# A change to a kernel

A Trainium2 kernel in raw Bass. Each change is traced through the code before it is run; then its result is given, and at the end why.

## The inputs

From the reference program:

~~~python
D_MODEL = 1024
BATCH = 1
SEQ = 256
DEPTH = 1
HEAD_DIM = 64
N_Q_HEADS = D_MODEL // HEAD_DIM
N_KV_HEADS = N_Q_HEADS // 8
WINDOW = 128
ROPE_THETA = 10000.0
ATTN_WIDTH = N_Q_HEADS * HEAD_DIM
KV_WIDTH = N_KV_HEADS * HEAD_DIM
POOL_WINDOWS = (2, 4, 8, 16)
POOL_WIDTH = D_MODEL // 2
POOL_GROUP = POOL_WIDTH // len(POOL_WINDOWS)
N_BRANCHES = 2
IN_WIDTH = ATTN_WIDTH + 2 * KV_WIDTH + POOL_WIDTH + N_BRANCHES * D_MODEL
IN_SPLITS = (ATTN_WIDTH, ATTN_WIDTH + KV_WIDTH, ATTN_WIDTH + 2 * KV_WIDTH,
             ATTN_WIDTH + 2 * KV_WIDTH + POOL_WIDTH)
N_EXPERTS = 32
TOP_K = 4
D_FF = D_MODEL
SWIGLU_LIMIT = 7.0
SWIGLU_ALPHA = 1.702
MOE_BLOCK = 256
RMS_EPS = 1e-5
MAX_POS_OFFSET = 1024
kernel_name = 'hybrid_swa_sink_pool_moe_block'
_drawn_inputs = setup_inputs
def setup_inputs(seed: int = 0) -> dict:
    key = jax.random.key(seed)
    ks = jax.random.split(key, 24)
    f32 = jnp.float32
    L = DEPTH
    def nrm(k, shape, scale):
        return jax.random.normal(k, shape, f32) * scale
    x = nrm(ks[0], (BATCH, SEQ, D_MODEL), 1.0)
    offsets = jax.random.randint(ks[1], (BATCH, 1), 0, MAX_POS_OFFSET, dtype=jnp.int32)
    positions = offsets + jnp.arange(SEQ, dtype=jnp.int32)[None, :]
    return {
        'x': x,
        'positions': positions,
        'norm_mix_g': 1.0 + nrm(ks[2], (L, D_MODEL), 0.02),
        'w_in': nrm(ks[3], (L, D_MODEL, IN_WIDTH), D_MODEL ** -0.5),
        'b_in': nrm(ks[4], (L, IN_WIDTH), 0.02),
        'attn_sinks': nrm(ks[5], (L, N_Q_HEADS), 0.5),
        'w_o_attn': nrm(ks[6], (L, ATTN_WIDTH, D_MODEL), ATTN_WIDTH ** -0.5),
        'b_o_attn': nrm(ks[7], (L, D_MODEL), 0.02),
        'w_pool_mix': nrm(ks[8], (L, len(POOL_WINDOWS), POOL_GROUP, POOL_GROUP), POOL_GROUP ** -0.5),
        'pool_scale': 1.0 + nrm(ks[9], (L, POOL_WIDTH), 0.02),
        'w_pool_up': nrm(ks[10], (L, POOL_WIDTH, D_MODEL), POOL_WIDTH ** -0.5),
        'w_out': nrm(ks[11], (L, D_MODEL, D_MODEL), D_MODEL ** -0.5),
        'norm_ffn_g': 1.0 + nrm(ks[12], (L, D_MODEL), 0.02),
        'w_router': nrm(ks[13], (L, D_MODEL, N_EXPERTS), D_MODEL ** -0.5),
        'b_router': nrm(ks[14], (L, N_EXPERTS), 0.01),
        'w_gate': nrm(ks[15], (L, N_EXPERTS, D_MODEL, D_FF), D_MODEL ** -0.5),
        'b_gate': nrm(ks[16], (L, N_EXPERTS, D_FF), 0.02),
        'w_up': nrm(ks[17], (L, N_EXPERTS, D_MODEL, D_FF), D_MODEL ** -0.5),
        'b_up': nrm(ks[18], (L, N_EXPERTS, D_FF), 0.02),
        'w_down': nrm(ks[19], (L, N_EXPERTS, D_FF, D_MODEL), D_FF ** -0.5),
        'b_down': nrm(ks[20], (L, N_EXPERTS, D_MODEL), 0.02),
        'norm_final_g': 1.0 + nrm(ks[21], (D_MODEL,), 0.02),
    }
def setup_inputs(seed=0):
    import zlib
    import numpy as np
    out = dict(_drawn_inputs(seed))
    spreads = {}
    factors = {'attn_sinks': 3.992, 'b_gate': 6.766, 'b_up': 8.0, 'b_down': 6.384, 'norm_final_g': 2.747}
    for name, (base, spread) in spreads.items():
        noise = np.random.default_rng([zlib.crc32(name.encode()), seed]).standard_normal(out[name].shape)
        drawn = base * np.exp(spread * noise) if base else spread * noise
        out[name] = jnp.asarray(drawn.astype(out[name].dtype))
    for name, factor in factors.items():
        out[name] = (out[name] * factor).astype(out[name].dtype)
    return out
~~~

## The kernel

This version passes the check below. Parts that the changes do not touch are left out, as marked.

~~~python
from contextlib import ExitStack
import concourse.bass as bass
from concourse import mybir
D = 1024
S = 256
P = 128
NT = S // P
KT = D // P
HALF = 512
NH = D // HALF
DH = 64
NQ = D // DH
NKV = NQ // 8
NPAIR = NQ // 2
ROT = DH // 2
KVW = NKV * DH
# ... lines 17 to 23 left out
NE = 32
TOPK = 4
CAP = 64
# ... lines 27 to 31 left out
RING = 12
BONUS = 7
CH_KT = 2
BPARTS = 3
CONST_COLS = {}
_at = 0
for _name, _width in (("ident", P), ("upper", P), ("slot_no", CAP), ("bias_sel", NE), ("entry_no", OVER),
                      ("upper32", NE), ("expert_no", 2), ("inv_freq", ROT), ("mask", 2 * P),
                      ("band", NG * 3 * P)):
    CONST_COLS[_name] = (_at, _at + _width)
    _at += _width
CONST_W = _at
def hybrid_block(nc, x, positions, norm_mix_g, w_in, b_in, attn_sinks, w_o_attn, b_o_attn, w_pool_mix,
# ... lines 45 to 50 stand in the diff
    ACT = mybir.ActivationFunctionType
    AX = mybir.AxisListType
    ctx = ExitStack()
    with ctx:
        def sb(name, shape, dt=f32):
            return ctx.enter_context(nc.sbuf_tensor(name, shape, dt))
        def sem(name):
            return ctx.enter_context(nc.semaphore(name))
        ring = sb("ring", [P, RING * CH_KT * D])
# ... lines 60 to 64 left out
        hT = sb("hT", [P, KT, S])
        h = sb("h", [P, NT, D])
        zq = sb("zq", [P, NT, D])
        zg = sb("zg", [P, 2, NT, D])
# ... lines 69 to 92 left out
        def cst(name, rows=P):
# ... lines 94 to 105 left out
        bias3 = kT[:, :, :, :].rearrange("p a b s -> p (a b s)").bitcast(bf16)[0:BPARTS * NE, :]
        b_dn = kpad[0:NE, :, :, :].rearrange("p a b s -> p (a b s)")
        stage = soft[0:BPARTS * NE, 0:2 * D].rearrange("p (b n) -> p b n", b=2)
        attnT = zq[:, :, :].rearrange("p t (k s) -> p (t k) s", s=S)
        pooledT = h[:, 0, :].rearrange("p (g s) -> p g s", s=S)
        mixedT = h[:, 1, :].rearrange("p (g s) -> p g s", s=S)
        pool_g = qT[:, :, :].rearrange("p (t k) s -> p t (k s)", t=NT)
# ... lines 113 to 142 left out
        bank = [ctx.enter_context(nc.psum_tensor(f"bank{n}", [P, HALF], f32)) for n in range(8)]
        G, U, Y, M = bank[0:2], bank[2:4], bank[4:6], bank[6:8]
        cols = {"kv": (D, D + 2 * KVW), "q0": (0, HALF), "q1": (HALF, D),
                "u": (D + 2 * KVW, D + 2 * KVW + POOLW)}
        g0 = IN_W - 2 * D
        for n in range(4):
            cols[f"g{n}"] = (g0 + n * HALF, g0 + (n + 1) * HALF)
# ... lines 150 to 156 stand in the diff
        def in_chunk(m):
            a, b = cols[order[m]]
            return place(m)[:, 0:KT * (b - a)].rearrange("p (k n) -> p k n", k=KT)
# ... lines 160 to 165 stand in the diff
            return n, ring[:, n * CH_KT * D:(n + 1) * CH_KT * D].rearrange("p (k n) -> p k n", k=CH_KT)
        mask_at = CONST_COLS["mask"][0]
        bonus_places = [m.rearrange("p (k n) -> p k n", k=CH_KT) for m in (
            zq[:, :, :].rearrange("p t d -> p (t d)"), zg[:, 1, :, :].rearrange("p t d -> p (t d)"),
            soft[:, 0:CH_KT * D], const_wmix[:, mask_at:mask_at + CH_KT * D], bias_zkv[:, :],
            zu_qT[:, 0:CH_KT * D], hT[:, :, :].rearrange("p k s -> p (k s)"))]
        B_ZQ, B_ZG, B_SOFT, B_CONST, B_ZKV, B_ZU, B_HT = range(BONUS)
        x_loaded = [sem(f"x_loaded{t}") for t in range(NT)]
        ident_loaded, small_loaded, wsmall_loaded = sem("ident_loaded"), sem("small_loaded"), sem("wsmall_loaded")
        g_mix_loaded, g_ffn_loaded, g_final_loaded = sem("g_mix_loaded"), sem("g_ffn_loaded"), sem("g_final_loaded")
        mix_loaded = [sem(f"mix_loaded{n}") for n in range(PLACES)]
        chunk_loaded = [sem(f"chunk_loaded{n}") for n in range(RING)]
        bonus_loaded = [sem(f"bonus_loaded{n}") for n in range(BONUS)]
        chunks_used = sem("chunks_used")
        bo_loaded, stage_loaded, bdn_loaded = sem("bo_loaded"), sem("stage_loaded"), sem("bdn_loaded")
        ones_ready, kpad_zeroed = sem("ones_ready"), sem("kpad_zeroed")
        bias3_ready = sem("bias3_ready")
# ... lines 183 to 188 stand in the diff
        kt_done, kt_copied, qt_done, qt_copied = sem("kt_done"), sem("kt_copied"), sem("qt_done"), sem("qt_copied")
        pooled_done, pooled_copied, mixed_done, mixed_copied = (
            sem("pooled_done"), sem("pooled_copied"), sem("mixed_done"), sem("mixed_copied"))
        score_done, masked, max_ready, exp_done, probs_ready = (
            sem("score_done"), sem("masked"), sem("max_ready"), sem("exp_done"), sem("probs_ready"))
# ... lines 194 to 201 stand in the diff
        top_ready, rexp_done, sel_ready, rank_done = (
            sem("top_ready"), sem("rexp_done"), sem("sel_ready"), sem("rank_done"))
        tabs_ready, cols_done, cols_ready, pos_done, oh_ready, over_done, over_ready = (
            sem("tabs_ready"), sem("cols_done"), sem("cols_ready"), sem("pos_done"), sem("oh_ready"),
            sem("over_done"), sem("over_ready"))
        pick_ready, pickw_ready, bsel_ready = sem("pick_ready"), sem("pickw_ready"), sem("bsel_ready")
        gathered, xgt_copied = sem("gathered"), sem("xgt_copied")
        gm_ready, sig_ready, um_ready, prod_ready, a_ready = (
            sem("gm_ready"), sem("sig_ready"), sem("um_ready"), sem("prod_ready"), sem("a_ready"))
        at_done, at_copied, back_done, back_copied = (
            sem("at_done"), sem("at_copied"), sem("back_done"), sem("back_copied"))
        y_copied, comb_done, comb_banks_free = (
            sem("y_copied"), sem("comb_done"), sem("comb_banks_free"))
        fin_sq, fin_root, fin_ms, fin_ready, stored = (
            sem("fin_sq"), sem("fin_root"), sem("fin_ms"), sem("fin_ready"), sem("stored"))
        def mixer_chunk_used(m):
            if m < NIN:
                return z_done, NT * (m + 1)
            if m == POOL_UP:
                return yp_done, NT * NH
            if m < WOUT:
                return ya_done, NT * (m - WO + 1)
            return out_proj_done, NT * (m - WOUT + 1)
        block = ctx.enter_context(nc.Block())
        UNITS = [(n, hp) for n in range(NT) for hp in range(NPAIR)]
        NU = len(UNITS)
        @block.sync
        def _(sp):
            for t in range(NT):
                sp.dma_start(resid[:, t, :], x[0, t * P:(t + 1) * P, :]).then_inc(x_loaded[t], 16)
                if t == 0:
                    sp.dma_start(gvec[:, :], norm_mix_g.to_broadcast([P, D])).then_inc(g_mix_loaded, 16)
            sp.dma_start(const[:, 0:P], consts[:, 0:P]).then_inc(ident_loaded, 16)
            def load_mixer(m):
                if m >= PLACES:
                    sp.wait_ge(*mixer_chunk_used(m - PLACES))
                if m < NIN:
                    a, b = cols[order[m]]
                    if m >= 3:
                        sp.wait_ge(z_ready, NT * (m - 2))
                    sp.dma_start(bias_in[:, m % 3, 0:b - a],
                                 b_in[:, a:b].to_broadcast([P, b - a])).then_inc(mix_loaded[m % PLACES], 16)
                    sp.dma_start(in_chunk(m), w_in[0, :, a:b].rearrange("(k p) n -> p k n", p=P)) \
                        .then_inc(mix_loaded[m % PLACES], 16)
                elif m == POOL_UP:
                    sp.dma_start(pool_up_sb, w_pool_up[0].rearrange("(k p) n -> p k n", p=P)) \
                        .then_inc(mix_loaded[m % PLACES], 16)
                else:
                    src, hh = (w_o_attn, m - WO) if m < WOUT else (w_out, m - WOUT)
                    sp.dma_start(half_chunk(m), src[0, :, hh * HALF:(hh + 1) * HALF]
                                 .rearrange("(k p) n -> p k n", p=P)).then_inc(mix_loaded[m % PLACES], 16)
            load_mixer(0)
            with nc.allow_non_contiguous_dma(reason="a few hundred words"):
                sp.dma_start(pos_i[:, :], positions[0].rearrange("(t p) -> p t", p=P)).then_inc(small_loaded, 16)
                sp.dma_start(pscale, pool_scale[0].rearrange("(g p) -> p g", p=P)).then_inc(small_loaded, 16)
            load_mixer(1)
            sp.dma_start(const[:, P:], consts[:, P:]).then_inc(small_loaded, 16)
            sp.dma_start(sinks, attn_sinks.to_broadcast([P, NQ])).then_inc(small_loaded, 16)
            sp.dma_start(b_rt, b_router.to_broadcast([P, NE])).then_inc(small_loaded, 16)
            load_mixer(2)
            sp.dma_start(wmix[:, :, :], w_pool_mix[0].rearrange("g c d -> c g d")).then_inc(wsmall_loaded, 16)
            sp.dma_start(w_rt[:, :, :], w_router[0].rearrange("(k p) e -> p k e", p=P)).then_inc(wsmall_loaded, 16)
# ... lines 264 to 266 left out
            def load_chunk(j, expert_a, expert_b, early=False, bonus=None):
                which, piece_no, side = j // 8, j % 8 // 2, j % 2
                e = (expert_a, expert_b)[side]
                n, dst = chunk_place(j, early)
                signal = chunk_loaded[n]
                if bonus is not None:
                    dst, signal = bonus_places[bonus], bonus_loaded[bonus]
                rows = slice(piece_no * CH_KT * P, (piece_no + 1) * CH_KT * P)
                sp.dma_start(dst, matrices[which][0, bass.ds(e, 1), rows, :]
                             .rearrange("o (k p) n -> p (o k) n", p=P)).then_inc(signal, 16)
            def chunk_free(count):
                sp.wait_ge(chunks_used, count)
                sp.nop(nofuse=True)
# ... lines 280 to 305 stand in the diff
                chunk_free(j - RING - BONUS + 1)
                load_chunk(j, 0, 1)
            for j in range(BONUS):
                chunk_free(CHUNKS + j - RING - BONUS + 1)
                load_chunk(j, 2, 3)
            with sp.Fori(1, PAIRS - 1) as i:
# ... lines 312 to 320 left out
            sp.wait_ge(over_ready, 1)
# ... lines 322 to 330 left out
            for t in range(NT):
                sp.wait_ge(fin_ready, t + 1)
                sp.dma_start(out[0, t * P:(t + 1) * P, :], h[:, t, :]).then_inc(stored, 16)
            sp.wait_ge(stored, 16 * NT)
        @block.tensor
        def _(pe):
            mm = nc.tensor.matmul
            ident = cst("ident")
            def transposes(dst, srcs, identity=ident):
# ... lines 340 to 349 stand in the diff
                for q in range(2):
                    transposes(bank[4 + 2 * t + q], [h[:, t, (4 * q + n) * P:(4 * q + n + 1) * P] for n in range(4)]) \
                        .then_inc(ht_done, 1)
            def project(m, t, kts=range(KT)):
                a, b = cols[order[m]]
                for k in kts:
# ... lines 356 to 373 stand in the diff
            project_all(3)
            pe.wait_ge(z_ready, NT * 4)
            pe.wait_ge(small_loaded, 16 * 5)
            band = cst("band").rearrange("p (g n) -> p g n", g=NG)
            for g in range(NG):
                dst = bank[6 + g // 2][:, (g % 2) * S:(g % 2 + 1) * S]
                mm(dst[:, 0:P], zu[:, 0, g * P:(g + 1) * P], band[:, g, 0:P], start=True, stop=True)
# ... lines 381 to 389 left out
            pe.wait_ge(qrot_ready, 1)
            pe.wait_ge(kt_copied, 2)
            for q in range(4):
                if q < 2:
                    dst = bank[4 + q]
                else:
                    pe.wait_ge(mixed_copied, NG if q == 2 else NG)
                    dst = bank[4 + q]
# ... lines 398 to 417 left out
            def outputs(s):
# ... lines 419 to 421 left out
                if s >= 1:
                    pe.wait_ge(o_copied, s)
                for k in range(n + 1):
                    for par in range(2):
                        last = mm(bank[7][DH * par:DH * (par + 1), (s % 4) * P:(s % 4 + 1) * P],
# ... lines 427 to 429 left out
                last.then_inc(pv_done, 1)
            for s in range(NU + 3):
# ... lines 432 to 435 left out
                for m, t, k in todo[s * per_step:(s + 1) * per_step]:
# ... lines 437 to 439 left out
                    last = project(m, t, [k])
                    if k == KT - 1:
                        last.then_inc(z_done, 1)
                if s >= 3:
                    outputs(s - 3)
            mix_arrived(POOL_UP)
            pe.wait_ge(z_ready, NT * NIN)
            for t in range(NT):
                for hh in range(NH):
                    for g in range(NG):
# ... lines 450 to 476 stand in the diff
                    transposes(bank[2 * t + q], [h[:, t, (4 * q + n) * P:(4 * q + n + 1) * P] for n in range(4)]) \
                        .then_inc(h2t_done, 1)
            for t in range(NT):
                pe.wait_ge(h2t_copied, 2 * t + 2)
                for k in range(KT):
                    last = mm(bank[4 + t][0:NE, 0:P], w_rt[:, k, :], hT[:, k, t * P:(t + 1) * P],
                              start=(k == 0), stop=(k == KT - 1))
                last.then_inc(logits_done, 1)
# ... lines 485 to 492 left out
            for t in range(NT):
                last = mm(bank[4][0:NE, 0:CAP], sel_bf[:, t, :], ones_bf[:, 0:CAP], start=(t == 0), stop=(t == NT - 1))
            last.then_inc(rank_done, 1)
            def gather(first=False):
                for k in range(KT):
                    for t in range(NT):
                        last = mm(M[k // 4][:, (k % 4) * P:(k % 4 + 1) * P], h[:, t, k * P:(k + 1) * P],
                                  pick[:, t, :, :], start=(t == 0), stop=(t == NT - 1))
                    if k % 4 == 3:
                        last.then_inc(gathered, 1)
            def overflow_places():
# ... lines 504 to 506 left out
                mm(bank[5][0:1, 32:33], ones_f[:, 0:1], over_n, start=True, stop=True).then_inc(pos_done, 1)
# ... lines 508 to 520 left out
            for q in range(2):
                for t in range(NT):
                    last = nc.tensor.transpose(bank[4][0:NE, (2 * q + t) * P:(2 * q + t + 1) * P],
                                               (rank_tab, comb_tab)[q][:, t, 0:NE], ident)
            last.then_inc(cols_done, 1)
            pe.wait_ge(bias3_ready, 2)
            def expert_pair(i, first=False):
                def weights(j):
# ... lines 529 to 531 left out
                    n, src = chunk_place(j, early=first and j < RING)
# ... lines 533 to 535 left out
                def layer(which, dst, lhs, after=None):
                    for c in range(4):
# ... lines 538 to 540 left out
                        for k in range(CH_KT):
                            kt = c * CH_KT + k
                            for hh in range(NH):
                                for side, w in ((0, wa), (1, wb)):
                                    last = mm(dst[hh][side * CAP:(side + 1) * CAP, :],
# ... lines 546 to 568 left out
                for hh in range(NH):
# ... lines 570 to 572 left out
                    if hh == 0:
                        pe.wait_ge(pickw_ready, i + 1)
                        for t in range(NT):
                            last = nc.tensor.transpose(
                                U[0][:, t * P:(t + 1) * P],
                                pickw[:, t, :, :].rearrange("p x s -> p (x s)"), ident)
                        last.then_inc(back_done, 1)
# ... lines 580 to 586 left out
                for t in range(NT):
                    for hh in range(NH):
                        sl = slice(hh * HALF, (hh + 1) * HALF)
                        if t == 0:
                            pe.wait_ge(y_copied, i * 2 + hh + 1)
                        last = mm((M, U)[t][hh][:, :], back[:, t * P:(t + 1) * P], y_sb[:, sl],
                                  start=True, stop=not first)
                        if first:
                            last = mm((M, U)[t][hh][:, :], rank_cols[:, 1, t * P:(t + 1) * P], b_dn[:, sl],
                                      start=False, stop=True)
                        last.then_inc(comb_done, 1)
# ... lines 598 to 606 left out
        def _(act):
            def copy(dst, src):
                return nc.scalar.activation(dst, src, ACT.Copy)
            nc.scalar.preload_act_table(ACT.Sqrt)
            for t in range(NT):
                act.wait_ge(x_loaded[t], 16)
                nc.scalar.activation(h[:, t, :], resid[:, t, :], ACT.Square, accum_out=ssq[:, t:t + 1]) \
# ... lines 614 to 631 stand in the diff
                     bank[6 + q][:, :].rearrange("p (g s) -> p g s", g=2)).then_inc(pooled_copied, 1)
            for g in range(NG):
                act.wait_ge(mixed_done, g // 2 * 2 + 2)
                nc.scalar.activation(mixedT[:, g, :], bank[6 + g // 2][:, (g % 2) * S:(g % 2 + 1) * S],
# ... lines 636 to 641 left out
            def exps(s):
# ... lines 643 to 645 left out
                for par in range(2):
                    sl = probs[:, s % 3, par * keys:(par + 1) * keys]
# ... lines 648 to 650 left out
            def pt_copy(s):
# ... lines 652 to 655 left out
                copy(pT[:, s % 2, 0:2 * P * (n + 1)], bank[6][:, 0:2 * P * (n + 1)]).then_inc(pt_copied, 1)
            def o_copy(s):
                n, hp = UNITS[s]
                act.wait_ge(pv_done, s + 1)
                copy(attnT[:, hp, n * P:(n + 1) * P], bank[7][:, (s % 4) * P:(s % 4 + 1) * P]).then_inc(o_copied, 1)
            for s in range(NU + 3):
                if s < NU:
                    exps(s)
                if 2 <= s < NU + 2:
# ... lines 665 to 679 stand in the diff
                    .then_inc(sq_done, 1)
                act.wait_ge(ms_ready, NT + t + 1)
                nc.scalar.activation(rms[:, t:t + 1], ms[:, t:t + 1], ACT.Sqrt).then_inc(root_done, 1)
            for q in range(4):
                act.wait_ge(h2t_done, q + 1)
                copy(hT[:, 4 * (q % 2):4 * (q % 2) + 4, (q // 2) * P:(q // 2 + 1) * P],
                     bank[q][:, :].rearrange("p (k s) -> p k s", k=4)).then_inc(h2t_copied, 1)
            for t in range(NT):
                act.wait_ge(logits_done, t + 1)
                copy(lgT[:, t, :], bank[4 + t][0:NE, 0:P]).then_inc(logits_copied, 1)
# ... lines 690 to 699 left out
            def expert_pair(i):
# ... lines 701 to 705 left out
                for hh in range(NH):
# ... lines 707 to 709 left out
                    if hh == 0:
                        act.wait_ge(back_done, i + 1)
                        copy(back[:, :], U[0][:, 0:S]).then_inc(back_copied, 1)
                act.wait_ge(chunks_used, i * CHUNKS + CHUNKS)
                for hh in range(NH):
                    copy(y_sb[:, hh * HALF:(hh + 1) * HALF], Y[hh][:, :]).then_inc(y_copied, 1)
# ... lines 716 to 732 left out
        def _(dve):
            v = nc.vector
            seq = [0]
            def link(ins):
                seq[0] += 1
                ins.then_inc(dve_seq, 1)
                dve.wait_ge(dve_seq, seq[0])
            def norm(t, n, ready):
                dve.wait_ge(sq_done, n)
                v.tensor_scalar(ms[:, t:t + 1], ssq[:, t:t + 1], 1.0 / D, EPS, ALU.mult, ALU.add) \
                    .then_inc(ms_ready, 1)
                dve.wait_ge(root_done, n)
# ... lines 745 to 753 stand in the diff
                link(v.tensor_scalar(ang[:, t, :], cst("inv_freq"), posf[:, t:t + 1], None, ALU.mult))
            MAGIC = 12582912.0
            link(v.tensor_scalar(rk, ang, 0.15915494309189535, MAGIC, ALU.mult, ALU.add))
            link(v.tensor_scalar(rk, rk, MAGIC, None, ALU.subtract))
            for part in (6.28125, 0.0019350051879882812, 3.0199159819305583e-07):
                link(v.scalar_tensor_tensor(ang, rk, -part, ang, ALU.mult, ALU.add))
# ... lines 760 to 762 left out
            v.tensor_scalar(rk, rk, 1.5707963267948966, None, ALU.add).then_inc(ang_ready, 1)
# ... lines 764 to 767 left out
            def take_z(m, t):
                dve.wait_ge(z_done, NT * m + t + 1)
                a, b = cols[order[m]]
                v.tensor_tensor(z_dst[order[m]](t), bank[2 * (m % 2) + t][:, 0:b - a], bias_in[:, m % 3, 0:b - a],
                                ALU.add).then_inc(z_ready, 1)
            def rope(src, heads, dst, t):
                def wide(table):
                    return table[:, t, None, :].to_broadcast([P, 2 * heads, ROT])
                s4 = src.rearrange("p (a r) -> p a r", r=ROT)
                sn = tmp[:, 0:heads * DH]
                link(v.tensor_tensor(sn.rearrange("p (a r) -> p a r", r=ROT), s4, wide(sin_t), ALU.mult))
                link(v.tensor_tensor(s4, s4, wide(cos_t), ALU.mult))
                s_ = src.rearrange("p (a c r) -> p a c r", c=2, r=ROT)
                n_ = sn.rearrange("p (a c r) -> p a c r", c=2, r=ROT)
                link(v.tensor_tensor(dst[:, :, 0, :], s_[:, :, 0, :], n_[:, :, 1, :], ALU.subtract))
# ... lines 783 to 788 stand in the diff
            for t in range(NT):
                k4 = kpad[:, t, :, :].rearrange("p (g r) (c d) -> p g r c d", g=NKV, c=2)
# ... lines 791 to 807 stand in the diff
                n, hp = UNITS[s]
                keys = P * (n + 1)
                pr = probs[:, s % 3, 0:2 * keys].rearrange("p (a k) -> p a k", a=2)
                dve.wait_ge(score_done, s + 1)
                mask = cst("mask")[:, 2 * P - keys:2 * P]
                for par in range(2):
                    ins = v.scalar_tensor_tensor(pr[:, par, :],
                                                 bank[4 + s % 2][:, par * keys:(par + 1) * keys],
                                                 DH ** -0.5, mask, ALU.mult, ALU.add)
                ins.then_inc(masked, 1)
# ... lines 818 to 822 left out
                v.tensor_tensor(esink, snk, mx, ALU.subtract).then_inc(max_ready, 1)
            def soft_b(s):
# ... lines 825 to 829 left out
                for par in range(2):
                    sl = probs[:, s % 3, par * keys:(par + 1) * keys]
                    ins = v.tensor_scalar(sl, sl, rden[:, par:par + 1], None, ALU.mult)
                ins.then_inc(probs_ready, 1)
            done_per_step = -(-((NIN - 5) * NT * KT) // NU)
            taken = 5 * NT
            for s in range(NU):
# ... lines 837 to 839 left out
                soft_b(s)
                while taken < NT * NIN and (taken - 5 * NT + 1) * KT <= s * done_per_step:
                    take_z(taken // NT, taken % NT)
                    taken += 1
# ... lines 844 to 849 stand in the diff
                for hh in range(NH):
                    sl = slice(hh * HALF, (hh + 1) * HALF)
                    dve.wait_ge(yp_done, 2 * t + hh + 1)
                    v.tensor_tensor(pool_g[:, t, sl], bank[2 * t + hh][:, :], zg[:, 1, t, sl], ALU.mult) \
                        .then_inc(dve_seq, 1)
                    seq[0] += 1
            dve.wait_ge(dve_seq, seq[0])
            for t in range(NT):
# ... lines 858 to 893 stand in the diff
                dve.wait_ge(lt_done, t + 1)
                link(v.tensor_tensor(lg[:, t, :], bank[6 + t][:, 0:NE], b_rt, ALU.add))
                link(v.max(v8[:, t, :], lg[:, t, :]))
                v.tensor_scalar(neg_top[:, t:t + 1], v8[:, t, 0:1], -1.0, None, ALU.mult).then_inc(top_ready, 1)
# ... lines 898 to 923 left out
            for lv in range(LEVELS):
                ins = v.tensor_scalar(over_in[:, lv:lv + 1], bank[4][0:NE, 0:1], float(CAP * (lv + 1)), None,
                                      ALU.is_gt)
            ins.then_inc(tabs_ready, 1)
# ... lines 928 to 967 left out
            def expert_pair(i, first=False):
# ... lines 969 to 982 left out
                for hh in range(NH):
                    sl = slice(hh * HALF, (hh + 1) * HALF)
# ... lines 985 to 994 left out
                for n in range(4):
                    t, hh = n // 2, n % 2
                    sl = slice(hh * HALF, (hh + 1) * HALF)
# ... lines 998 to 1019 left out
        def _(pool):
# ... lines 1021 to 1043 left out
def shape_constants():
    import numpy as np
    def at(name):
# ... lines 1047 to 1056 left out
        for blk, (src, t0) in enumerate(((0, 0), (0, P), (P, P))):
# ... lines 1058 to 1089 left out
~~~

## The check

Each version is built for the chip and then run in the instruction-level simulator with its race detector on. The run must end, and the outputs must be finite and agree with the reference within bounds. A version can fail by a data race, a semaphore race, a deadlock, NaN or inf, wrong values, a read of memory that it has not written, or a refusal by the build. The simulator fills memory that was never written with NaN and refuses most reads of bytes that still belong to an earlier tile.

## Change 1, to the kernel above

~~~diff
--- before.py
+++ after.py
@@ -45,6 +45,7 @@
                  pool_scale, w_pool_up, w_out, norm_ffn_g, w_router, b_router, w_gate, b_gate, w_up,
                  b_up, w_down, b_down, norm_final_g, consts, out):
     f32 = mybir.dt.float32
+    f32r = mybir.dt.float32r
     bf16 = mybir.dt.bfloat16
     i32 = mybir.dt.int32
     ALU = mybir.AluOpType
@@ -150,7 +151,7 @@
         order = ["kv", "q0", "q1", "u", "g0", "g1", "g2", "g3"]
         NIN = len(order)
         POOL_UP, WO, WOUT, MIXN = NIN, NIN + 1, NIN + 3, NIN + 5
-        PLACES = RING * CH_KT * D // (KT * HALF)
+        PLACES = 4
         PW = KT * HALF
         def place(m):
             return ring[:, (m % PLACES) * PW:(m % PLACES + 1) * PW]
@@ -160,6 +161,35 @@
         def half_chunk(m):
             return place(m).rearrange("p (k n) -> p k n", k=KT)
         pool_up_sb = place(POOL_UP).rearrange("p (k n) -> p k n", k=NG)
+        def f32r_at(name, words, base, shift=0):
+            addr = nc.lookup_mls(base).memorylocations[0].addr + 4 * shift
+            return nc.alloc_sbuf_tensor_at(name, [P, words], f32r, offset=addr).ap()
+        def by_tokens(ap):
+            return ap.rearrange("p (k s) -> p k s", s=S)
+        GRAN = 1024
+        SLOTS = 4
+        w_low_all = f32r_at("w_low", PLACES * PW, ring)
+        x_high = by_tokens(f32r_at("x_high", KT * S, ring, PLACES * PW))
+        x_low = by_tokens(f32r_at("x_low", KT * S, ring, PLACES * PW + KT * S))
+        w_high_all = f32r_at("w_high", SLOTS * GRAN, ring, PLACES * PW + 2 * KT * S)
+        m_high = by_tokens(f32r_at("m_high", KT * S, hT))
+        m_low = by_tokens(f32r_at("m_low", KT * S, zq))
+        PIECES = []
+        first_piece = {}
+        for m in list(range(5)) + list(range(WO, MIXN)):
+            first_piece[m] = len(PIECES)
+            width = cols[order[m]][1] - cols[order[m]][0] if m < NIN else HALF
+            PIECES += [(m, c) for c in range(KT * width // GRAN)]
+        NP_IN = first_piece[WO]
+        def piece_views(n):
+            m, c = PIECES[n]
+            width = cols[order[m]][1] - cols[order[m]][0] if m < NIN else HALF
+            nk = GRAN // width
+            at = (m % PLACES) * PW + c * GRAN
+            return (range(c * nk, (c + 1) * nk), ring[:, at:at + GRAN],
+                    w_high_all[:, n % SLOTS * GRAN:(n % SLOTS + 1) * GRAN], w_low_all[:, at:at + GRAN])
+        def mixer_loaded(m):
+            return mix_loaded[m % PLACES], sum(32 if n < NIN else 16 for n in range(m % PLACES, m + 1, PLACES))
         FIRST = 2
         def chunk_place(j, early=False):
             n = (j + FIRST - (0 if early else BONUS)) % RING
@@ -183,6 +213,9 @@
         dve_seq, act_seq = sem("dve_seq"), sem("act_seq")
         sq_done, root_done, ms_ready, h_ready = sem("sq_done"), sem("root_done"), sem("ms_ready"), sem("h_ready")
         ht_done, ht_copied = sem("ht_done"), sem("ht_copied")
+        w_high_ready, w_low_ready, w_high_used = sem("w_high_ready"), sem("w_low_ready"), sem("w_high_used")
+        ht_high_ready, ht_low_ready = sem("ht_high_ready"), sem("ht_low_ready")
+        at_high_ready, at_low_ready = sem("at_high_ready"), sem("at_low_ready")
         z_done, z_ready = sem("z_done"), sem("z_ready")
         ang_ready, sin_ready = sem("ang_ready"), sem("sin_ready")
         krot_ready, qrot_ready = sem("krot_ready"), sem("qrot_ready")
@@ -194,8 +227,8 @@
         pt_done, pt_copied, pv_done, o_copied = sem("pt_done"), sem("pt_copied"), sem("pv_done"), sem("o_copied")
         gates_ready, yp_done, ya_done, merged_ready = (
             sem("gates_ready"), sem("yp_done"), sem("ya_done"), sem("merged_ready"))
-        mt_done, mt_copied, out_proj_done, x1_ready = (
-            sem("mt_done"), sem("mt_copied"), sem("out_proj_done"), sem("x1_ready"))
+        mt_done, mt_high_ready, mt_low_ready, out_proj_done, x1_ready = (
+            sem("mt_done"), sem("mt_high_ready"), sem("mt_low_ready"), sem("out_proj_done"), sem("x1_ready"))
         h2_ready, h2t_done, h2t_copied, logits_done, logits_copied, lt_done = (
             sem("h2_ready"), sem("h2t_done"), sem("h2t_copied"), sem("logits_done"),
             sem("logits_copied"), sem("lt_done"))
@@ -280,26 +313,27 @@
             def load_first(*js):
                 for j in js:
                     n = chunk_place(j, early=True)[0] // 2
-                    last = max(m for m in range(MIXN) if m % PLACES == n)
-                    sp.wait_ge(*mixer_chunk_used(last))
+                    if n == PLACES:
+                        sp.wait_ge(ya_done, NT * NH)
+                    elif n > PLACES:
+                        sp.wait_ge(out_proj_done, NT * NH)
+                    else:
+                        sp.wait_ge(*mixer_chunk_used(max(m for m in range(MIXN) if m % PLACES == n)))
                     load_chunk(j, 0, 1, early=True)
             def load_bonus(b):
                 load_chunk(RING + b, 0, 1, bonus=b)
-            load_first(0, 1)
             sp.wait_ge(pv_done, NU)
             sp.wait_ge(z_ready, NT * NIN)
             load_bonus(B_ZKV)
             load_bonus(B_CONST)
-            load_first(2, 3, 4, 5)
-            sp.wait_ge(bias3_ready, 2)
-            load_bonus(B_SOFT)
-            load_first(6, 7)
-            sp.wait_ge(ya_done, NT * NH)
-            load_bonus(B_ZQ)
+            load_first(0, 1, 2, 3, 6, 7)
             sp.wait_ge(merged_ready, NT * NH)
             load_bonus(B_ZG)
             load_bonus(B_ZU)
-            load_first(8, 9, 10, 11)
+            sp.wait_ge(bias3_ready, 2)
+            load_bonus(B_SOFT)
+            load_first(4, 5, 8, 9, 10, 11)
+            load_bonus(B_ZQ)
             sp.wait_ge(logits_done, NT)
             load_bonus(B_HT)
             for j in range(RING + BONUS, CHUNKS):
@@ -340,10 +374,8 @@
                 for n, src in enumerate(srcs):
                     last = nc.tensor.transpose(dst[:, n * P:(n + 1) * P], src, identity)
                 return last
-            mix_seen = [0] * PLACES
             def mix_arrived(m):
-                mix_seen[m % PLACES] += 32 if m < NIN else 16
-                pe.wait_ge(mix_loaded[m % PLACES], mix_seen[m % PLACES])
+                pe.wait_ge(*mixer_loaded(m))
             pe.wait_ge(ident_loaded, 16)
             for t in range(NT):
                 pe.wait_ge(h_ready, t + 1)
@@ -356,18 +388,32 @@
                     last = mm(bank[2 * (m % 2) + t][:, 0:b - a], hT[:, k, t * P:(t + 1) * P], in_chunk(m)[:, k, :],
                               start=(k == 0), stop=(k == KT - 1))
                 return last
+            def split_piece(n, dst, x_hi, x_lo, ts=range(NT), done=None):
+                kts, _, high, low = piece_views(n)
+                high = high.rearrange("p (k n) -> p k n", k=len(kts))
+                low = low.rearrange("p (k n) -> p k n", k=len(kts))
+                pe.wait_ge(w_low_ready, n + 1)
+                for t in ts:
+                    x = slice(t * P, (t + 1) * P)
+                    for kk, k in enumerate(kts):
+                        mm(dst(t), x_lo[:, k, x], high[:, kk, :], start=(k == 0), stop=False)
+                        ins = mm(dst(t), x_hi[:, k, x], high[:, kk, :], start=False, stop=False)
+                        if t == NT - 1 and k == kts[-1]:
+                            ins.then_inc(w_high_used, 1)
+                        ins = mm(dst(t), x_hi[:, k, x], low[:, kk, :], start=False, stop=(k == KT - 1))
+                        if k == KT - 1:
+                            ins.then_inc(done, 1)
             def project_all(m):
-                mix_arrived(m)
                 if m >= 2:
                     pe.wait_ge(z_ready, NT * (m - 1))
-                for t in range(NT):
-                    if m == 0:
-                        pe.wait_ge(ht_copied, 2 * t + 2)
-                    last = project(m, t)
-                    last.then_inc(z_done, 1)
+                a, b = cols[order[m]]
+                for n in range(first_piece[m], first_piece[m + 1] if m < 4 else NP_IN):
+                    split_piece(n, lambda t: bank[2 * (m % 2) + t][:, 0:b - a], x_high, x_low, done=z_done)
+            pe.wait_ge(ht_low_ready, 2 * NT)
             project_all(0)
             project_all(1)
             pe.wait_ge(krot_ready, 1)
+            pe.wait_ge(ht_copied, 2 * NT)
             for t in range(NT):
                 transposes(bank[4 + t], [kpad[:, t, n, :] for n in range(2 * NKV)]).then_inc(kt_done, 1)
             project_all(2)
@@ -450,27 +496,27 @@
                         last = mm(bank[2 * t + hh][:, :], mixedT[:, g, t * P:(t + 1) * P],
                                   pool_up_sb[:, g, hh * HALF:(hh + 1) * HALF], start=(g == 0), stop=(g == NG - 1))
                     last.then_inc(yp_done, 1)
+            def merged_transposed(hh):
+                for t in range(NT):
+                    pe.wait_ge(merged_ready, 2 * hh + t + 1)
+                    transposes(bank[2 * t + hh],
+                               [zg[:, 0, t, (4 * hh + n) * P:(4 * hh + n + 1) * P] for n in range(4)]) \
+                        .then_inc(mt_done, 1)
+            pe.wait_ge(at_low_ready, 2)
             pe.wait_ge(o_copied, NU)
-            for hh in range(NH):
-                mix_arrived(WO + hh)
-                for t in range(NT):
-                    for k in range(KT):
-                        last = mm(bank[4 + 2 * t + hh][:, :], attnT[:, k, t * P:(t + 1) * P],
-                                  half_chunk(WO + hh)[:, k, :], start=(k == 0), stop=(k == KT - 1))
-                    last.then_inc(ya_done, 1)
-            for q in range(4):
-                hh, t = q // 2, q % 2
-                pe.wait_ge(merged_ready, q + 1)
-                transposes(bank[2 * t + hh], [zg[:, 0, t, (4 * hh + n) * P:(4 * hh + n + 1) * P] for n in range(4)]) \
-                    .then_inc(mt_done, 1)
-            pe.wait_ge(mt_copied, 4)
-            for hh in range(NH):
-                mix_arrived(WOUT + hh)
-                for t in range(NT):
-                    for k in range(KT):
-                        last = mm(bank[4 + 2 * t + hh][:, :], hT[:, k, t * P:(t + 1) * P],
-                                  half_chunk(WOUT + hh)[:, k, :], start=(k == 0), stop=(k == KT - 1))
-                    last.then_inc(out_proj_done, 1)
+            for n in range(NP_IN, first_piece[WOUT]):
+                hh = PIECES[n][0] - WO
+                split_piece(n, lambda t: bank[4 + 2 * t + hh][:, :], x_high, x_low, done=ya_done)
+                if n == first_piece[WOUT] - 2:
+                    merged_transposed(0)
+            for n in range(first_piece[WOUT], first_piece[WOUT + 1]):
+                pe.wait_ge(mt_low_ready, 2 if n < first_piece[WOUT] + 2 else 4)
+                split_piece(n, lambda t: bank[4 + 2 * t][:, :], m_high, m_low, done=out_proj_done)
+                if n == first_piece[WOUT]:
+                    merged_transposed(1)
+            for t in range(NT):
+                for n in range(first_piece[WOUT + 1], len(PIECES)):
+                    split_piece(n, lambda t: bank[4 + 2 * t + 1][:, :], m_high, m_low, ts=[t], done=out_proj_done)
             for t in range(NT):
                 pe.wait_ge(h2_ready, t + 1)
                 for q in range(2):
@@ -614,18 +660,32 @@
                     .then_inc(sq_done, 1)
                 act.wait_ge(ms_ready, t + 1)
                 nc.scalar.activation(rms[:, t:t + 1], ms[:, t:t + 1], ACT.Sqrt).then_inc(root_done, 1)
+            def w_high(*pieces):
+                for n in pieces:
+                    _, raw, high, _ = piece_views(n)
+                    act.wait_ge(*mixer_loaded(PIECES[n][0]))
+                    if n >= SLOTS:
+                        act.wait_ge(w_high_used, n - SLOTS + 1)
+                    copy(high, raw).then_inc(w_high_ready, 1)
             for t in range(NT):
                 for q in range(2):
                     act.wait_ge(ht_done, 2 * t + q + 1)
+                    copy(x_high[:, 4 * q:4 * q + 4, t * P:(t + 1) * P],
+                         bank[4 + 2 * t + q][:, :].rearrange("p (k s) -> p k s", k=4)).then_inc(ht_high_ready, 1)
+            w_high(0, 1, 2, 3)
+            for t in range(NT):
+                for q in range(2):
                     copy(hT[:, 4 * q:4 * q + 4, t * P:(t + 1) * P],
                          bank[4 + 2 * t + q][:, :].rearrange("p (k s) -> p k s", k=4)).then_inc(ht_copied, 1)
             act.wait_ge(ang_ready, 1)
             nc.scalar.activation(sin_t, ang, ACT.Sin).then_inc(sin_ready, 1)
             nc.scalar.activation(cos_t, rk, ACT.Sin).then_inc(sin_ready, 1)
+            w_high(4, 5, 6, 7, 8, 9)
             for t in range(NT):
                 act.wait_ge(kt_done, t + 1)
                 copy(kT[:, :, :, t * P:(t + 1) * P],
                      bank[4 + t][:, :].rearrange("p (g r s) -> p g r s", g=NKV, r=2)).then_inc(kt_copied, 1)
+            w_high(*range(10, NP_IN))
             for q in range(2):
                 act.wait_ge(pooled_done, 2 * q + 2)
                 copy(pooledT[:, 2 * q:2 * q + 2, :],
@@ -665,15 +725,25 @@
                     pt_copy(s - 2)
                 if s >= 3:
                     o_copy(s - 3)
+                if NU - SLOTS <= s < NU:
+                    w_high(NP_IN + s - (NU - SLOTS))
+            act.wait_ge(o_copied, NU)
+            for q in range(2):
+                copy(x_high[:, 4 * q:4 * q + 4, :], attnT[:, 4 * q:4 * q + 4, :]).then_inc(at_high_ready, 1)
             act.wait_ge(z_ready, NT * NIN)
             for br in (1, 0):
                 for t in range(NT):
                     nc.scalar.activation(zg[:, br, t, :], zg[:, br, t, :], ACT.Sigmoid).then_inc(gates_ready, 1)
-            for q in range(4):
-                hh, t = q // 2, q % 2
-                act.wait_ge(mt_done, q + 1)
-                copy(hT[:, 4 * hh:4 * hh + 4, t * P:(t + 1) * P],
-                     bank[2 * t + hh][:, :].rearrange("p (k s) -> p k s", k=4)).then_inc(mt_copied, 1)
+            def merged_high(hh):
+                for t in range(NT):
+                    act.wait_ge(mt_done, 2 * hh + t + 1)
+                    copy(m_high[:, 4 * hh:4 * hh + 4, t * P:(t + 1) * P],
+                         bank[2 * t + hh][:, :].rearrange("p (k s) -> p k s", k=4)).then_inc(mt_high_ready, 1)
+            w_high(*range(NP_IN + SLOTS, NP_IN + 11))
+            merged_high(0)
+            w_high(NP_IN + 11)
+            merged_high(1)
+            w_high(*range(NP_IN + 12, len(PIECES)))
             for t in range(NT):
                 act.wait_ge(x1_ready, NT + t + 1)
                 nc.scalar.activation(h[:, t, :], resid[:, t, :], ACT.Square, accum_out=ssq[:, t:t + 1]) \
@@ -745,9 +815,23 @@
                 link(v.reciprocal(rstd[:, t:t + 1], rms[:, t:t + 1]))
                 v.scalar_tensor_tensor(h[:, t, :], resid[:, t, :], rstd[:, t:t + 1], gvec[:, :],
                                        ALU.mult, ALU.mult).then_inc(ready, 1)
+            def w_low(*pieces):
+                for n in pieces:
+                    _, raw, high, low = piece_views(n)
+                    dve.wait_ge(w_high_ready, n + 1)
+                    v.tensor_tensor(low, raw, high.bitcast(f32), ALU.subtract).then_inc(w_low_ready, 1)
+            def low_of_bank(dst, src, high, ready):
+                v.tensor_tensor(dst, src[:, :].rearrange("p (k s) -> p k s", k=4), high.bitcast(f32),
+                                ALU.subtract).then_inc(ready, 1)
             dve.wait_ge(g_mix_loaded, 16)
             for t in range(NT):
                 norm(t, t + 1, h_ready)
+            for t in range(NT):
+                for q in range(2):
+                    at = (slice(None), slice(4 * q, 4 * q + 4), slice(t * P, (t + 1) * P))
+                    dve.wait_ge(ht_high_ready, 2 * t + q + 1)
+                    low_of_bank(x_low[at], bank[4 + 2 * t + q], x_high[at], ht_low_ready)
+            w_low(0, 1, 2, 3)
             dve.wait_ge(small_loaded, 16 * 5)
             link(v.tensor_copy(posf, pos_i[:, :]))
             for t in range(NT):
@@ -783,6 +867,7 @@
                 return v.tensor_tensor(dst[:, :, 1, :], s_[:, :, 1, :], n_[:, :, 0, :], ALU.add)
             for t in range(NT):
                 take_z(0, t)
+            w_low(4, 5)
             dve.wait_ge(z_ready, NT)
             dve.wait_ge(sin_ready, 2)
             dve.wait_ge(kpad_zeroed, 1)
@@ -791,17 +876,21 @@
                 link(rope(zkv[:, t, 0:KVW], NKV, k4[:, :, 0, 0, :].rearrange("p g (c r) -> p g c r", c=2), t))
                 last = v.tensor_copy(k4[:, :, 1, 1, :], k4[:, :, 0, 0, :])
             last.then_inc(krot_ready, 1)
-            for m in (1, 2):
-                for t in range(NT):
-                    take_z(m, t)
+            w_low(6, 7)
+            for t in range(NT):
+                take_z(1, t)
+            w_low(8, 9, 10, 11)
+            for t in range(NT):
+                take_z(2, t)
+            w_low(12, 13)
             dve.wait_ge(z_ready, NT * 3)
-            for t in range(NT):
-                ins = rope(zq[:, t, :], NQ, zq[:, t, :].rearrange("p (a c r) -> p a c r", c=2, r=ROT), t)
-                if t < NT - 1:
-                    link(ins)
-                    take_z(3, 0)
-            take_z(3, 1)
-            ins.then_inc(qrot_ready, 1)
+            link(rope(zq[:, 0, :], NQ, zq[:, 0, :].rearrange("p (a c r) -> p a c r", c=2, r=ROT), 0))
+            w_low(14, 15)
+            for t in range(NT):
+                take_z(3, t)
+            rope(zq[:, 1, :], NQ, zq[:, 1, :].rearrange("p (a c r) -> p a c r", c=2, r=ROT), 1) \
+                .then_inc(qrot_ready, 1)
+            w_low(16, 17)
             for t in range(NT):
                 take_z(4, t)
             def soft_a(s):
@@ -844,6 +933,22 @@
             while taken < NT * NIN:
                 take_z(taken // NT, taken % NT)
                 taken += 1
+            w_low(NP_IN, NP_IN + 1)
+            for q in range(2):
+                dve.wait_ge(at_high_ready, q + 1)
+                v.tensor_tensor(x_low[:, 4 * q:4 * q + 4, :], attnT[:, 4 * q:4 * q + 4, :],
+                                x_high[:, 4 * q:4 * q + 4, :].bitcast(f32), ALU.subtract).then_inc(at_low_ready, 1)
+            w_low(NP_IN + 2, NP_IN + 3)
+            def split_bias(n, q):
+                rows = slice(0, q * NE)
+                ins = v.tensor_copy(bias3[rows, n * D:(n + 1) * D], stage[rows, n, :])
+                if q > 1:
+                    link(ins)
+                    rows = slice(0, (q - 1) * NE)
+                    link(v.tensor_tensor(stage[rows, n, :], stage[rows, n, :],
+                                         bias3[rows, n * D:(n + 1) * D], ALU.subtract))
+                else:
+                    ins.then_inc(bias3_ready, 1)
             dve.wait_ge(bo_loaded, 16)
             for t in range(NT):
                 dve.wait_ge(gates_ready, t + 1)
@@ -858,36 +963,46 @@
                 dve.wait_ge(gates_ready, NT + t + 1)
                 link(v.tensor_tensor(zg[:, 1, t, :], zg[:, 0, t, :], b_oa, ALU.mult))
                 link(v.tensor_tensor(pool_g[:, t, :], pool_g[:, t, :], zg[:, 1, t, :], ALU.add))
-            def split_bias(n):
-                for q in range(BPARTS, 0, -1):
-                    rows = slice(0, q * NE)
-                    part = bias3[rows, n * D:(n + 1) * D]
-                    ins = v.tensor_copy(part, stage[rows, n, :])
-                    if q > 1:
-                        link(ins)
-                        rows = slice(0, (q - 1) * NE)
-                        link(v.tensor_tensor(stage[rows, n, :], stage[rows, n, :],
-                                             bias3[rows, n * D:(n + 1) * D], ALU.subtract))
-                ins.then_inc(bias3_ready, 1)
+            def merge(hh):
+                sl = slice(hh * HALF, (hh + 1) * HALF)
+                for t in range(NT):
+                    dve.wait_ge(ya_done, 2 * hh + t + 1)
+                    link(v.tensor_tensor(zg[:, 0, t, sl], bank[4 + 2 * t + hh][:, :], zg[:, 0, t, sl], ALU.mult))
+                    v.tensor_tensor(zg[:, 0, t, sl], zg[:, 0, t, sl], pool_g[:, t, sl], ALU.add) \
+                        .then_inc(merged_ready, 1)
+            def merged_low(hh):
+                for t in range(NT):
+                    at = (slice(None), slice(4 * hh, 4 * hh + 4), slice(t * P, (t + 1) * P))
+                    dve.wait_ge(mt_high_ready, 2 * hh + t + 1)
+                    low_of_bank(m_low[at], bank[2 * t + hh], m_high[at], mt_low_ready)
+            w_low(NP_IN + 4, NP_IN + 5)
             dve.wait_ge(stage_loaded, 16 * 2 * BPARTS)
-            for q in range(4):
-                if q % 2 == 0:
-                    split_bias(q // 2)
-                hh, t = q // 2, q % 2
+            split_bias(0, 3)
+            split_bias(0, 2)
+            w_low(NP_IN + 6, NP_IN + 7)
+            merge(0)
+            split_bias(0, 1)
+            w_low(NP_IN + 8, NP_IN + 9)
+            merged_low(0)
+            merge(1)
+            w_low(NP_IN + 10, NP_IN + 11)
+            merged_low(1)
+            split_bias(1, 3)
+            w_low(NP_IN + 12, NP_IN + 13)
+            split_bias(1, 2)
+            w_low(NP_IN + 14, NP_IN + 15)
+            split_bias(1, 1)
+            dve.wait_ge(g_ffn_loaded, 16)
+            def add_mixer(hh, t):
                 sl = slice(hh * HALF, (hh + 1) * HALF)
-                dve.wait_ge(ya_done, q + 1)
-                link(v.tensor_tensor(zg[:, 0, t, sl], bank[4 + 2 * t + hh][:, :], zg[:, 0, t, sl], ALU.mult))
-                v.tensor_tensor(zg[:, 0, t, sl], zg[:, 0, t, sl], pool_g[:, t, sl], ALU.add) \
-                    .then_inc(merged_ready, 1)
-            for q in range(4):
-                hh, t = q // 2, q % 2
-                sl = slice(hh * HALF, (hh + 1) * HALF)
-                dve.wait_ge(out_proj_done, q + 1)
+                dve.wait_ge(out_proj_done, 2 * hh + t + 1)
                 v.tensor_tensor(resid[:, t, sl], resid[:, t, sl], bank[4 + 2 * t + hh][:, :], ALU.add) \
                     .then_inc(x1_ready, 1)
-            dve.wait_ge(x1_ready, 4)
-            dve.wait_ge(g_ffn_loaded, 16)
-            for t in range(NT):
+            for t in range(NT):
+                add_mixer(0, t)
+            for t in range(NT):
+                add_mixer(1, t)
+                dve.wait_ge(x1_ready, NT + t + 1)
                 norm(t, NT + t + 1, h2_ready)
             dve.wait_ge(ones_ready, 4)
             for t in range(NT):
~~~

### Trace

1. Hunks in order.
- Adds `f32r`; `PLACES` goes from 6 to 4.
- Adds float32r tensors by `alloc_sbuf_tensor_at`: `w_low`, `x_high`, `x_low`, `w_high` over `ring`, `m_high` over `hT`, `m_low` over `zq`; adds `PIECES`, `piece_views`, `mixer_loaded`.
- New semaphores `w_*`, `ht_*`, `at_*`, `mt_high_ready`, `mt_low_ready`; `mt_copied` goes.
- SP: new `load_first` waits, reordered early and bonus loads.
- PE: `split_piece` (three matmuls per k) for mixers 0-4 and 9-12, `merged_transposed`.
- ACT: `w_high`, `x_high` copies, later `hT` copies, `merged_high`.
- DVE: `w_low`, `low_of_bank`, interleaved `take_z`, rope, `split_bias`, `merge`, `add_mixer`.

2. Layout and counts. `ring` holds 24576 words, `PW` = 4096. `w_low` is 0..16383, `x_high` 16384..18431, `x_low` 18432..20479, `w_high` 20480..24575: an exact fit. Pieces: kv 2 (n 0-1), q0 2-5, q1 6-9, u 10-13, g0 14-17, `NP_IN` = 18; mixer 9 is 18-21, 10 is 22-25, 11 is 26-29, 12 is 30-33. `mixer_loaded` sums per place: place 1 is 32, 64, 80 (m = 1, 5, 9), as the removed `mix_seen` counted. The DVE write of `low` is in place on `raw`, after `w_high_ready` n+1.

3. Operand legality. ACT and DVE write float32r tensors that only matmuls read as float32r; DVE reads them through `bitcast(f32)`. Both matmul operands are float32r, output 128 partitions by at most 512 columns. Whether the builder accepts overlaid tensors and engine writes in float32r, the Trainium skill does not say; a refusal stays possible.

4. Does the start of the kernel collide in banks 4-7? ACT copies bank b into `x_high` and raises `ht_high_ready` b-3. DVE `low_of_bank` waits for that count and reads the same bank b, after ACT's first read. ACT then runs `w_high(0, 1, 2, 3)` and afterwards reads the four banks again:
`copy(hT[:, 4 * q:4 * q + 4, t * P:(t + 1) * P], bank[4 + 2 * t + q]...).then_inc(ht_copied, 1)`.
The `act.wait_ge(ht_done, ...)` line now stands in the earlier loop; this second loop has no wait. The waits inside `w_high` for n = 0..3 are only `mixer_loaded` of m = 0 and 1, because `n >= SLOTS` is false. Mixers 0 and 1 are below `PLACES` and below 3, so SP issues them with no wait. No chain leads from `ht_low_ready` to ACT before these copies.

5. What follows from step 4. DVE's four reads of banks 4, 5, 6, 7 and ACT's second four reads of the same banks are unordered, on all 128 partitions. The Trainium skill, "PSUM — Partial Sum Buffer", states that two engines on one bank and quadrant at once raise a collision, a ScalarE read against a VectorE read included, and that colliding readers get wrong data. DVE can start on bank 7 only once ACT's fourth copy ends, and it reaches these reads after `norm` for t = 1. ACT has four SBUF copies in between, which makes a real overlap unlikely in time, but only timing separates them. This is a PSUM bank conflict that nothing orders, present on every schedule.

6. The writes into those banks. The `kpad` transposes into banks 4 and 5 wait on `ht_copied` 4 and follow `ht_low_ready` 4, so both readers are done. Banks 6 and 7 are next written by the band matmuls, later on PE and behind the same waits.

7. `w_high` slot reuse. Piece n takes slot n % 4; ACT waits `w_high_used` n-3. The increment sits on the last matmul that reads `high` (t = 1, last k), and "TensorE: Matmul & The Clock Gate" states matmuls finish in program order. DVE's read of `high` for piece n-4 precedes `w_low_ready`, which PE waited on. For pieces 30-33 PE makes two passes and only `ts=[1]` increments; no later piece reuses the slots, and `w_high(30..33)` needs counts 27..30 from pieces 26-29. Closed.

8. Deadlock in the first half? ACT `w_high(4..9)` needs pieces 0..5 used. DVE `take_z(0)` needs pieces 0-1, then `w_low(4, 5)`, rope, `krot_ready`; `sin_ready` is raised before `w_high(4..)`. PE runs pieces 0-5, kt transposes, 6-9. ACT copies kT, then `w_high(10..17)`: n = 14 needs mixer 4, loaded after `z_done` 2 and `z_ready` 4. n = 17 needs piece 13, which needs `w_low(12, 13)` and `z_ready` 4. `w_low(14, 15)` needs pieces 10, 11 used, which precede `take_z(3)`. `w_low(16, 17)` precedes `take_z(4)`; the place of `project_all(4)` on PE is in lines left out.

9. The softmax loop. `w_high(18..21)` at s = 12..15 needs mixer 9 in place 1, loaded after `z_done` 12 (mixer 5). There are 48 `todo` items at 3 per step; mixer 5 ends at step 5. SP first issues mixer 8, which waits `z_done` 10. Mixer 7 waits `z_ready` 10 only. No cycle appears in the printed lines.

10. Second half. ACT rewrites `x_high` after `o_copied` 16, which follows PE's projections through `pv_done`. Mixer 10 waits `z_done` 14, 11 `z_done` 16, 12 `yp_done` 4. PE runs 18-24, `merged_transposed(0)` needs `merge(0)`, which follows `w_low(24, 25)`; `w_high(25)` needs piece 21 used. `w_high(28)` needs piece 24, then `merged_high(0)`. `w_high(29)` needs piece 25. Piece 26 needs `merged_low(0)`, after `w_low(26, 27)`. `merge(1)` needs `ya_done` 4 from piece 25. Piece 28 needs `mt_low_ready` 4, after `w_low(28, 29)` and `merged_high(1)`. All resolve.

11. Overwrites in the second half. `m_low` covers `attnT`; its write follows `mt_high_ready`, hence the `at_low` reads on PE's chain through `at_low_ready` 2. Piece 26 writes bank 4 after `merged_ready` 2; piece 30 writes bank 5 after `merged_ready` 4. `merged_high` and `merged_low` read banks 0-3 in semaphore order. `m_high` over `hT` is written after `mt_done`, behind PE's last `hT` read. The later h2 transposes into banks 0-3 follow `mt_low_ready` 4.

12. SP early loads. j = 0, 1 use place 1 and wait `ya_done` 2; j = 2, 3 place 2, `ya_done` 4; j = 6, 7 land on `x_high`/`x_low` after `ya_done` 4; j = 4, 5 wait `out_proj_done` 2; j = 8, 9 on `w_high` and j = 10, 11 on place 0 wait `out_proj_done` 4. `B_ZQ` follows those waits, so `m_low` is finished.

13. Rope. The last `rope` no longer precedes `take_z(3, 1)`; `qrot_ready` is on its final instruction and t = 0 is linked.

14. Weighing. Counts, slots, overwrites and progress close. The one open place is steps 4-5: ACT's `hT` copies and DVE's `low_of_bank` reads share banks 4-7 with no ordering, at the very start of the run. A build refusal over float32r would come earlier but rests on nothing printed. If the detector ignores read against read in PSUM, the version would likely pass. The forecast is a PSUM bank conflict.

Verdict before the run: it fails with a data race (chance of passing: 35 in 100).

### Result

The version failed with a data race.

~~~text
PsumBankConflict: PSUM bank conflict (core 0): Activation READ(bank4) and the earlier DVE READ(bank4) both use PSUM bank 4, partitions 0-31, and nothing orders them: the earlier instruction is DVE instruction #7 and engine Activation is only synchronized with DVE instructions through #6.
Prior Instruction I-2610 : DVE TensorTensor wait:S[ht_high_ready]>=1 out=[dt.float32r@x_low_51_set:[[2048, 128], [256, 4], [1, 128]]] in=[dt.float32@bank4_set:[[512, 128], [1, 512]], dt.float32@x_high_50_set:[[2048, 128], [256, 4], [1, 128]]] op=AluOpType.subtract  update:S[ht_low_ready]++1
Current Instruction I-2159 : ACT Activation out=[dt.float32@hT_set:[[2048, 128], [256, 4], [1, 128]]] in=[dt.float32@bank4_set:[[512, 128], [1, 512]], 0, 1, 0] func=ActivationFunctionType.Copy  update:S[ht_copied]++1
~~~

## Trying a fix

Steps 4 and 5 found it. Current I-2159 is ACT's `hT` copy of bank4; earlier I-2610, DVE instruction #7, is the first `low_of_bank` read; ACT is synchronized only through #6. Each copy in the wait-less loop needs its bank's `ht_low_ready` count.

~~~diff
--- before.py
+++ after.py
@@ -676,4 +676,5 @@
             for t in range(NT):
                 for q in range(2):
+                    act.wait_ge(ht_low_ready, 2 * t + q + 1)
                     copy(hT[:, 4 * q:4 * q + 4, t * P:(t + 1) * P],
                          bank[4 + 2 * t + q][:, :].rearrange("p (k s) -> p k s", k=4)).then_inc(ht_copied, 1)
~~~

DVE raises `ht_low_ready` once per bank, in the order 4, 5, 6, 7, so counts 1 to 4 cover each repeated read. Its low parts need only the four `x_high` copies, which ACT issues earlier, so no cycle forms. The `merged_high` and `merged_low` pair has no second ACT read. The main risk is a later fault in the overlays or left-out lines that this early stop hid. Chance of passing: 74 in 100.

The patched version passed the check.

The patched version passed, so the run confirms the ordering in the simulator; it was not run on a chip. The added wait cures the fault and gives up only the freedom of each `hT` copy to overlap or precede VectorE's read of its bank. The forecast's feared later fault did not appear.

## Why change 1 failed

The rule is in the Trainium skill, "PSUM — Partial Sum Buffer": two engines on one bank and 32-partition quadrant at once collide, read against read included. Before the change the printed code gave these transposes no second reader, and each `hT` copy stood behind its own `ht_done` wait. A chip would be harmed whenever the two reads overlap: that page reports status 1004 and wrong read data. Whether they overlap in time was not run.

The trace in hindsight. The forecast of a PSUM bank conflict was right, and steps 4 and 5 decided it.

Step 9 is false in "Mixer 7 waits `z_ready` 10 only": with `PLACES` at 4, `load_mixer(7)` first waits on `mixer_chunk_used(3)`, which is `z_done` 8. The slip changes nothing, since `z_ready` 10 implies that count.

The results settle two doubts: the build accepts the float32r overlays (step 3), and the detector reports read against read in PSUM (step 14). Step 5's "real overlap unlikely" is a timing guess, not run. Steps 8 and 9 rested on left-out lines for `project_all(4)` and `todo`; the patched version, otherwise identical, ran without deadlock.

To carry over. When a change adds a second engine that reads a PSUM bank, or moves a copy away from its wait, list every TensorE, ScalarE and VectorE access to that bank. For each pair on different engines that touches the same 32-partition quadrant, find the chain of waits that orders it, reads against reads included.
